# A change to a kernel

A Trainium2 kernel in Tile. Each change is traced through the code before it is run; then its result is given, and at the end why.

## The reference

~~~python
import math
import jax, jax.numpy as jnp
from jax import lax
import numpy as np
D_MODEL = 1024
BATCH = 1
SEQ = 256
DEPTH = 2
N_META = 16
N_MIXERS = 2
POOL_WINDOWS = (2, 4, 8, 16)
N_POOL_GROUPS = len(POOL_WINDOWS)
POOL_GROUP = D_MODEL // N_POOL_GROUPS
DIFF_HEAD_DIM = 64
DIFF_HEADS = D_MODEL // (2 * DIFF_HEAD_DIM)
D_FF = 256 * ((8 * D_MODEL // 3 + 255) // 256)
Q_BLOCK = 128
EPS = 1e-6
N_POOL_LAYERS = (DEPTH + 1) // 2
N_ATTN_LAYERS = DEPTH // 2
kernel_name = 'hybrid_pool_diffattn_macaron'
def rmsnorm(x, g):
    xf = x.astype(jnp.float32)
    y = xf * lax.rsqrt(jnp.mean(xf * xf, axis=-1, keepdims=True) + EPS)
    return (y * g.astype(jnp.float32)).astype(x.dtype)
def swiglu(h, w1, w3, w2):
    return (jax.nn.silu(h @ w1) * (h @ w3)) @ w2
def lambda_init_fn(layer_idx):
    return 0.8 - 0.6 * math.exp(-0.3 * layer_idx)
def causal_multiscale_pool(h, w, b, scale):
    bsz, L, D = h.shape
    hf = h.astype(jnp.float32)
    cs = jnp.pad(jnp.cumsum(hf, axis=1), ((0, 0), (1, 0), (0, 0)))
    hg = hf.reshape(bsz, L, N_POOL_GROUPS, POOL_GROUP)
    csg = cs.reshape(bsz, L + 1, N_POOL_GROUPS, POOL_GROUP)
    t = jnp.arange(L)
    pooled = []
    for g, win in enumerate(POOL_WINDOWS):
        lo = jnp.maximum(t + 1 - win, 0)
        cnt = (t + 1 - lo).astype(jnp.float32)
        pooled.append((csg[:, 1:, g] - csg[:, lo, g]) / cnt[None, :, None])
    pooled = jnp.stack(pooled, axis=2)
    diff = (pooled - hg).astype(h.dtype)
    y = jnp.einsum('blgc,gcd->blgd', diff, w) + b
    return y.reshape(bsz, L, D) * scale
def diff_attention(h, w_qkv, w_o, lq1, lk1, lq2, lk2, subln_g, lambda_init):
    bsz, L, D = h.shape
    H, d = DIFF_HEADS, DIFF_HEAD_DIM
    q, k, v = jnp.split(h @ w_qkv, 3, axis=-1)
    q = q.reshape(bsz, L, H, 2, d)
    k = k.reshape(bsz, L, H, 2, d)
    v = v.reshape(bsz, L, H, 2 * d)
    lam = (jnp.exp(jnp.sum(lq1.astype(jnp.float32) * lk1.astype(jnp.float32)))
           - jnp.exp(jnp.sum(lq2.astype(jnp.float32) * lk2.astype(jnp.float32)))
           + lambda_init)
    n_blk = -(-L // Q_BLOCK)
    Lp = n_blk * Q_BLOCK
    qb = jnp.pad(q, ((0, 0), (0, Lp - L), (0, 0), (0, 0), (0, 0)))
    qb = qb.reshape(bsz, n_blk, Q_BLOCK, H, 2, d).transpose(1, 0, 2, 3, 4, 5)
    key_pos = jnp.arange(L)
    neg = jnp.finfo(jnp.float32).min
    def block(args):
        qi, i = args
        s = jnp.einsum('bqhcd,bkhcd->bhcqk', qi, k).astype(jnp.float32) * (d ** -0.5)
        qpos = i * Q_BLOCK + jnp.arange(Q_BLOCK)
        mask = key_pos[None, :] <= qpos[:, None]
        p = jax.nn.softmax(jnp.where(mask, s, neg), axis=-1)
        a = p[:, :, 0] - lam * p[:, :, 1]
        return jnp.einsum('bhqk,bkhe->bqhe', a.astype(v.dtype), v)
    o = lax.map(block, (qb, jnp.arange(n_blk)))
    o = o.transpose(1, 0, 2, 3, 4).reshape(bsz, Lp, H, 2 * d)[:, :L]
    o = rmsnorm(o, subln_g) * (1.0 - lambda_init)
    return o.reshape(bsz, L, H * 2 * d) @ w_o
def setup_inputs(seed: int = 0) -> dict:
    key = jax.random.key(seed)
    ks = jax.random.split(key, 20)
    f32 = jnp.float32
    nrm = lambda k, s, sc: jax.random.normal(k, s, f32) * sc
    gain = lambda k, s: 1.0 + 0.02 * jax.random.normal(k, s, f32)
    NP, NA = N_POOL_LAYERS, N_ATTN_LAYERS
    return {
        'x': jax.random.normal(ks[0], (BATCH, SEQ, D_MODEL), f32),
        'meta_tokens': nrm(ks[1], (N_META, D_MODEL), 1.0),
        'ffn_norm_pre': gain(ks[2], (DEPTH, 2, D_MODEL)),
        'ffn_norm_post': gain(ks[3], (DEPTH, 2, D_MODEL)),
        'ffn_w1': nrm(ks[4], (DEPTH, 2, D_MODEL, D_FF), D_MODEL ** -0.5),
        'ffn_w3': nrm(ks[5], (DEPTH, 2, D_MODEL, D_FF), D_MODEL ** -0.5),
        'ffn_w2': nrm(ks[6], (DEPTH, 2, D_FF, D_MODEL), D_FF ** -0.5),
        'mix_norm_pre': gain(ks[7], (DEPTH, D_MODEL)),
        'mix_norm_post': gain(ks[8], (DEPTH, D_MODEL)),
        'pool_w': nrm(ks[9], (NP, N_POOL_GROUPS, POOL_GROUP, POOL_GROUP), POOL_GROUP ** -0.5),
        'pool_b': nrm(ks[10], (NP, N_POOL_GROUPS, POOL_GROUP), 0.01),
        'pool_scale': 1.0 + 0.1 * jax.random.normal(ks[11], (NP, D_MODEL), f32),
        'attn_w_qkv': nrm(ks[12], (NA, D_MODEL, 3 * D_MODEL), D_MODEL ** -0.5),
        'attn_w_o': nrm(ks[13], (NA, D_MODEL, D_MODEL), D_MODEL ** -0.5),
        'attn_lambda_q1': nrm(ks[14], (NA, DIFF_HEAD_DIM), 0.1),
        'attn_lambda_k1': nrm(ks[15], (NA, DIFF_HEAD_DIM), 0.1),
        'attn_lambda_q2': nrm(ks[16], (NA, DIFF_HEAD_DIM), 0.1),
        'attn_lambda_k2': nrm(ks[17], (NA, DIFF_HEAD_DIM), 0.1),
        'attn_subln': gain(ks[18], (NA, 2 * DIFF_HEAD_DIM)),
    }
def reference(x, meta_tokens, ffn_norm_pre, ffn_norm_post, ffn_w1, ffn_w3, ffn_w2,
              mix_norm_pre, mix_norm_post, pool_w, pool_b, pool_scale,
              attn_w_qkv, attn_w_o, attn_lambda_q1, attn_lambda_k1, attn_lambda_q2,
              attn_lambda_k2, attn_subln):
    bsz = x.shape[0]
    meta = jnp.broadcast_to(meta_tokens[None].astype(x.dtype), (bsz, N_META, x.shape[-1]))
    h = jnp.concatenate([meta, x], axis=1)
    for i in range(DEPTH):
        f = swiglu(rmsnorm(h, ffn_norm_pre[i, 0]), ffn_w1[i, 0], ffn_w3[i, 0], ffn_w2[i, 0])
        h = h + 0.5 * rmsnorm(f, ffn_norm_post[i, 0])
        hn = rmsnorm(h, mix_norm_pre[i])
        j = i // N_MIXERS
        if i % N_MIXERS == 0:
            m = causal_multiscale_pool(hn, pool_w[j], pool_b[j], pool_scale[j])
        else:
            m = diff_attention(hn, attn_w_qkv[j], attn_w_o[j], attn_lambda_q1[j],
                               attn_lambda_k1[j], attn_lambda_q2[j], attn_lambda_k2[j],
                               attn_subln[j], lambda_init_fn(i))
        h = h + rmsnorm(m, mix_norm_post[i])
        f = swiglu(rmsnorm(h, ffn_norm_pre[i, 1]), ffn_w1[i, 1], ffn_w3[i, 1], ffn_w2[i, 1])
        h = h + 0.5 * rmsnorm(f, ffn_norm_post[i, 1])
    return h[:, N_META:]
_drawn_inputs = setup_inputs
def setup_inputs(seed=0):
    import zlib
    import numpy as np
    out = dict(_drawn_inputs(seed))
    spreads = {}
    factors = {'ffn_norm_post': 3.119,
     'attn_lambda_q1': 200.0,
     'attn_subln': 200.0,
     'mix_norm_pre': 3.01,
     'mix_norm_post': 3.499}
    for name, (base, spread) in spreads.items():
        noise = np.random.default_rng([zlib.crc32(name.encode()), seed]).standard_normal(out[name].shape)
        drawn = base * np.exp(spread * noise) if base else spread * noise
        out[name] = __import__('jax').numpy.asarray(drawn.astype(out[name].dtype))
    for name, factor in factors.items():
        out[name] = (out[name] * factor).astype(out[name].dtype)
    return out
~~~

## The kernel

This version passes the check below. Parts that the changes do not touch are left out, as marked.

~~~python
import math
from contextlib import ExitStack
import concourse.bass as bass
import concourse.tile as tile
from concourse import mybir
from concourse._compat import with_exitstack
from concourse.masks import make_identity
F32 = mybir.dt.float32
F32R = mybir.dt.float32r
AF = mybir.ActivationFunctionType
ALU = mybir.AluOpType
ENG = mybir.EngineType
PSUM = bass.MemoryType.PSUM
P = 128
D = 1024
NK = D // P
NMETA = 16
SEQ = 256
L = NMETA + SEQ
FF = 2816
NB = FF // P
H = 8
HD = 64
EPS = 1e-6
WINDOWS = (2, 4, 8, 16)
NEG = -3.0e38
LAMBDA_INIT = 0.8 - 0.6 * math.exp(-0.3)
UNIT = 1024
W2_CUT = (8, 7, 7)
# ... lines 30 to 39 stand in the diff
C_ALL = 113
# ... lines 41 to 47 stand in the diff
        src, n = self.units[u][:2]
        self.raws[u] = self.raw_pool.tile([P, UNIT], F32, tag="raw", name="raw")
# ... lines 50 to 56 stand in the diff
        if u == len(self.units):
            return
# ... lines 59 to 64 stand in the diff
        hi = self.pool.tile([P, UNIT], F32R, tag="whi", name="whi", bufs=WT_BUFS + 1)
        self.nc.scalar.copy(out=hi[:, :n], in_=self.raws[u][:, :n])
        self.parts[u] = [hi, None]
    def split(self, count=1):
        for _ in range(count):
            u = self.done
            if u == len(self.units):
                return
            while self.highs <= min(u + 1, len(self.units) - 1):
# ... lines 74 to 79 stand in the diff
            hi = self.parts[u][0]
            self.nc.vector.tensor_tensor(lo[:, :n], raw[:, :n], hi[:, :n].bitcast(F32), ALU.subtract)
# ... lines 82 to 94 stand in the diff
def trunk(ctx, tc, ht, w13a, w13b, w2t, w2n, wqkva, wqkv, wo, wp, vec, lamv, mask, band, fix, gpost, out):
    nc = tc.nc
    ctx.enter_context(tc.manual_schedule(engines={ENG.PE, ENG.Activation, ENG.DVE, ENG.SP}))
    const = ctx.enter_context(tc.tile_pool(name="const", bufs=1))
    act = ctx.enter_context(tc.tile_pool(name="act", bufs=1))
    raw_pool = ctx.enter_context(tc.tile_pool(name="raw", bufs=RAW_BUFS))
    wt = ctx.enter_context(tc.tile_pool(name="wt", bufs=WT_BUFS))
    tmp = ctx.enter_context(tc.tile_pool(name="tmp", bufs=2))
    units = []
    early = ExitStack()
    bands = early.enter_context(tc.tile_pool(name="bands", bufs=1, side="right")).tile([P, 4, 672], F32R, name="bands")
    def up_units(i, b):
        return [(w13b[i, b - 3, c], 1024) for c in range(2)]
    def ffn_units(i):
        units.extend((w13a[i, k], 768) for k in range(NK))
        for b in range(3, NB):
            units.extend(up_units(i, b))
            if i == 0 and b % 4 == 0 and b < 20:
                units.append((band[:, b // 4 - 1], 672, bands[:, b // 4 - 1]))
        for j in range(NK):
            at = 0
            for m in W2_CUT:
# ... lines 117 to 123 stand in the diff
    units.extend((wqkv[hh, c], 1024) for hh in range(H - 2) for c in range(3))
    units.extend((wo[j], 1024) for j in range(NK))
    units.extend((w13a[3, k], 768) for k in range(NK))
    for b in range(3, NB):
        units.extend(up_units(3, b))
        units.append((w2n[b - 3], 1024))
    units.extend((w2n[b], 1024) for b in range(NB - 3, NB))
    w = Weights(nc, raw_pool, wt, units)
    h = [act.tile([P, L], F32, name=f"h{j}", tag=f"h{j}") for j in range(NK)]
    vt = const.tile([P, C_ALL], F32, name="vt")
    nc.scalar.dma_start(out=vt, in_=vec)
    for j in range(NK):
        nc.sync.dma_start(out=h[j], in_=ht[:, j, :])
        w.load_ahead(j + 1)
    ones = const.tile([P, P], F32, name="ones")
    nc.gpsimd.memset(ones, -0.5 / D)
    ones_e = const.tile([P, P], F32, name="ones_e")
    nc.gpsimd.memset(ones_e, -0.5 / P)
    eps_c = const.tile([P, 1], F32, name="eps_c")
    nc.gpsimd.memset(eps_c, EPS)
    zero_c = const.tile([P, 1], F32, name="zero_c")
    nc.gpsimd.memset(zero_c, 0.0)
    ident = const.tile([P, P], F32, name="ident")
    make_identity(nc, ident)
    dummy = const.tile([P, 1], F32, name="dummy")
    nc.scalar.activation(out=dummy, in_=eps_c, func=AF.Abs_reciprocal_sqrt)
    half = const.tile([P, 32], F32, name="half")
# ... lines 151 to 156 stand in the diff
    def mm3(out_ap, a, b, start, stop):
        nc.tensor.matmul(out_ap, lhsT=a[0], rhs=b[0], start=start, stop=False)
        nc.tensor.matmul(out_ap, lhsT=a[1], rhs=b[0], start=False, stop=False)
        nc.tensor.matmul(out_ap, lhsT=a[0], rhs=b[1], start=False, stop=stop)
    def wcol(parts, c, n=P):
        return parts[0][:, c:c + n], parts[1][:, c:c + n]
    def xcol(x, lo, hi):
        return x[0][:, lo:hi], x[1][:, lo:hi]
    def warm(bank, operand, count, n=256):
        idle = bank()
        for _ in range(count):
            nc.tensor.matmul(idle[:, :n], lhsT=operand[:, 0:P], rhs=operand[:, 0:n], start=True, stop=True)
    def newton(out, y, s, n, off):
        t = tmp.tile([P, L], F32, tag="nt", name="nt", bufs=1)[:, :n]
        nc.vector.tensor_tensor(t, y, y, ALU.mult)
        nc.vector.scalar_tensor_tensor(t, s, off, t, ALU.add, ALU.mult)
        nc.vector.scalar_tensor_tensor(out, t, 1.5, y, ALU.add, ALU.mult)
    def rsqrt_table(s, n, eps, tag, width=L):
        y = tmp.tile([P, width], F32, tag=f"ny{tag}", name="ny", bufs=1)[:, :n]
        nc.scalar.activation(out=y, in_=s, func=AF.Abs_reciprocal_sqrt, scale=-2.0, bias=eps_c if eps else zero_c)
        return y
    def rsqrt(s, n, eps, tag, width=L, ahead=None):
        y = rsqrt_table(s, n, eps, tag, width)
        if ahead is not None:
            table(ahead, y[:, 0:1])
        newton(y, y, s, n, -0.5 * EPS if eps else 0.0)
        return y
# ... lines 184 to 193 stand in the diff
            n = self.n
            for j, (a, b) in enumerate(self.post.ab):
                t = tmp.tile([P, L], F32, tag="rt", name="rt")
                nc.vector.tensor_tensor(t[:, :n], b[:, :n], self.post.y, ALU.mult)
# ... lines 198 to 241 stand in the diff
            nc.scalar.mul(out=hi, in_=h[j], mul=g)
# ... lines 243 to 253 stand in the diff
            self.sq = [None] * NK
# ... lines 255 to 271 stand in the diff
            n = self.n
            sq = tmp.tile([P, L], F32, tag="sq", name="sq", bufs=3)
            nc.scalar.activation(out=sq[:, :n], in_=y, func=AF.Square, scale=scale, bias=bias)
            self.sq[j] = sq
            if add and j < NK - 1:
                self.add(j)
        def add(self, j):
            n, sq = self.n, self.sq[j]
            if self.acc is None:
                self.acc = sq
            else:
                acc = tmp.tile([P, L], F32, tag="pacc", name="pacc")
                nc.vector.tensor_tensor(acc[:, :n], self.acc[:, :n], sq[:, :n], ALU.add)
                self.acc = acc
        def rms(self, bank, eps):
            n = self.n
            s = bank()
            nc.tensor.matmul(s[:, :n], lhsT=ones, rhs=self.acc[:, :n], start=True, stop=False)
            nc.tensor.matmul(s[:, :n], lhsT=ones, rhs=self.sq[NK - 1][:, :n], start=False, stop=True)
            self.s, self.off = s[:, :n], -0.5 * EPS if eps else 0.0
            self.y = rsqrt_table(self.s, n, eps, "r1")
# ... lines 293 to 299 stand in the diff
                for q, n in enumerate(spans):
                    nc.tensor.matmul(us[q][:, :n], lhsT=parts[k][a][:, q * P:(q + 1) * P], rhs=x[:, :n],
                                     start=start, stop=stop)
                start = False
        res.begin()
        ahead = sum(x is not None for x in res.hi)
# ... lines 306 to 322 stand in the diff
            self.parts = {}
        def scale(self, u1):
            a = tmp.tile([P, L], F32, tag="ua", name="ua", bufs=3)
            nc.vector.tensor_tensor(a[:, :self.n], u1[:, :self.n], self.r2[:, :self.n], ALU.mult)
            return a
        def silu(self, a):
# ... lines 329 to 331 left out
        def product(self, b, s, u3):
            n, name = self.n, f"{b}" if self.per_block else ""
            bufs = 1 if self.per_block else 5
            nc.vector.tensor_tensor(s[:, :n], u3[:, :n], s[:, :n], ALU.mult)
            hi = self.pool.tile([P, n], F32R, tag="ghi" + name, name="ghi", bufs=bufs)
            lo = self.pool.tile([P, n], F32R, tag="glo" + name, name="glo", bufs=bufs)
            nc.scalar.copy(out=hi, in_=s[:, :n])
            self.parts[b] = (hi, lo)
            self.left = (lo, s, hi)
        def low(self):
            lo, s, hi = self.left
            nc.vector.tensor_tensor(lo, s[:, :self.n], hi.bitcast(F32), ALU.subtract)
        def group(self, us):
            ss = [self.silu(self.scale(us[2 * b])) for b in range(3)]
            left = []
            for b in range(3):
                self.product(b, ss[b], us[2 * b + 1])
                left.append(self.left)
            w.refill(1)
            for self.left in left:
                self.low()
            w.refill(1)
    def ffn(i, res, ps, post):
        n = L
        def bank():
            return ps.tile([P, 512], F32, tag="bank", name="bank")
        with tc.tile_pool(name=f"ffn{i}", bufs=1, reuse_waits="tile") as gp:
# ... lines 359 to 365 stand in the diff
            gate = Gate(n, r2, gp, True)
            gate.group(us)
            for b in range(3, NB):
                u1, u3 = bank(), bank()
                for c, u in enumerate((u1, u3)):
                    parts = w.take()
                    for k in range(NK):
                        mm3(u[:, :n], wcol(parts, k * P), res.x[k], k == 0, k == NK - 1)
                    if c == 0:
                        s = gate.silu(gate.scale(u1))
                        w.refill(2)
                    else:
                        gate.product(b, s, u3)
                        w.refill(1)
                        gate.low()
            table(AF.Abs_reciprocal_sqrt, gate.s[:, 0:1])
            for j in range(NK):
                y = bank()
                b = 0
                for q, m in enumerate(W2_CUT):
                    parts = w.take()
                    for o in range(m):
                        mm3(y[:, :n], wcol(parts, o * P), gate.parts[b], b == 0, b == NB - 1)
                        b += 1
                    if j < NK - 1 or q == 0:
                        w.refill(2)
                post.squared(j, y[:, :n])
                if j < NK - 1:
                    post.scaled(j, y[:, :n])
                    post.first(j)
            post.rms(bank, False)
            post.scaled(NK - 1, y[:, :n])
    def pool_mix(res, ps, post):
        def bank():
            return ps.tile([P, 512], F32, tag="bank", name="bank")
        tok = ((0, P), (P, 2 * P), (2 * P, L))
        rows = (P, P, NMETA)
        z = [[bank() for _ in rows] for _ in range(2)]
# ... lines 404 to 464 stand in the diff
        lam_t, lp, ls = lam
        def bank():
            return bank_of[0]()
        o_parts = [None] * H
        st = {}
        def evac_q(hh, q):
            qf = ap.tile([P, SEQ], F32, tag="qf", name="qf", bufs=3)
            nc.vector.tensor_tensor(qf, q[:, :SEQ], st["r2"][:, :SEQ], ALU.mult)
            st[hh] = {"q": qf}
        def evac_k(hh, k):
            kf = ap.tile([P, L], F32, tag="kf", name="kf", bufs=3)
            nc.vector.tensor_tensor(kf[:, NMETA:], k[:, :SEQ], st["r2"][:, :SEQ], ALU.mult)
            nc.vector.tensor_tensor(kf[:, :NMETA], k[:, SEQ:L], st["r2"][:, SEQ:L], ALU.mult)
# ... lines 478 to 482 left out
        def scores(hh):
            qf, kf = st[hh]["q"], st[hh]["k"]
            out_s = []
            for c in range(2):
                rows = slice(c * HD, (c + 1) * HD)
                b = bank()
                nc.tensor.matmul(b[:, 0:144], lhsT=qf[rows, :P], rhs=kf[rows, :144], start=True, stop=True)
# ... lines 490 to 521 left out
        def softmax_mix(hh):
            es, sm = st[hh]["es"][0], st[hh]["sm"]
            nc.vector.reciprocal(sm, sm)
            at = []
# ... lines 526 to 532 left out
        def atrans(hh):
# ... lines 534 to 540 left out
            at = ap.tile([P, 3 * P], F32, tag="at", name="at")
# ... lines 542 to 545 left out
        def mix(hh):
            vh = st[hh]["vh"]
            at, am = st[hh]["at"]
# ... lines 549 to 552 left out
            sq = ap.tile([P, SEQ], F32, tag="osq", name="osq")
            nc.scalar.activation(out=sq, in_=o[:, :SEQ], func=AF.Square)
            st[hh]["o"] = (o, sq)
        def norm(hh):
            n = SEQ
            o, sq = st[hh]["o"]
            s = bank()
            nc.tensor.matmul(s[:, :n], lhsT=ones_e, rhs=sq, start=True, stop=True)
            y = ap.tile([P, SEQ], F32, tag="oy", name="oy")
            nc.scalar.activation(out=y, in_=s[:, :n], func=AF.Ln, scale=-2.0, bias=eps_c)
            nc.scalar.activation(out=y, in_=y, func=AF.Exp, scale=-0.5)
            st[hh]["n"] = (s, y)
        def scale_o(hh):
            n = SEQ
# ... lines 567 to 569 left out
            of = ap.tile([P, SEQ], F32, tag="of", name="of")
            nc.vector.scalar_tensor_tensor(of, o[:, :SEQ], subg, y, ALU.mult, ALU.mult)
            hi = ap.tile([P, SEQ], F32R, tag=f"ohi{hh}", name="ohi", bufs=1)
            lo = ap.tile([P, SEQ], F32R, tag=f"olo{hh}", name="olo", bufs=1)
            nc.scalar.copy(out=hi, in_=of)
            nc.vector.tensor_tensor(lo, of, hi.bitcast(F32), ALU.subtract)
            o_parts[hh] = (hi, lo)
        us = [bank() for _ in range(6)]
        spans = [SEQ, L, L] * 2
        s2 = bank()
        nc.vector.memset(s2[:, 300:303], 0.0)
        def sums():
            nc.tensor.matmul(s2[:, :L], lhsT=ones, rhs=res.acc, start=True, stop=True)
# ... lines 583 to 589 stand in the diff
        nc.vector.tensor_tensor(lp, lam_t[:, 0::2, :], lam_t[:, 1::2, :], ALU.mult)
        nc.vector.tensor_reduce(ls, lp, mybir.AxisListType.X, ALU.add)
        nc.scalar.activation(out=ls, in_=ls, func=AF.Exp)
        nc.vector.tensor_tensor(nlam, ls[:, 1:2], ls[:, 0:1], ALU.subtract)
        nc.vector.tensor_scalar(nlam, nlam, -LAMBDA_INIT, None, ALU.add)
        for hh in range(2):
            evac_q(hh, us[3 * hh])
            evac_k(hh, us[3 * hh + 1])
            evac_v(hh, us[3 * hh + 2])
        def project(c):
            n = SEQ if c == 0 else L
            b = bank()
            parts = w.take()
            for k in range(NK):
                mm3(b[:, :n], wcol(parts, k * P), xcol(res.x[k], 0, n), k == 0, k == NK - 1)
            return b
        evac_q(2, project(0))
        w.refill(1)
# ... lines 608 to 617 left out
        w.refill(1)
# ... lines 619 to 622 left out
        w.refill(2)
# ... lines 624 to 626 left out
        ready = ()
        for hh in range(3, H):
            q = project(0)
            for m in ready:
                scale_o(m)
            evac_q(hh, q)
# ... lines 633 to 641 stand in the diff
            w.refill(2)
            evac_v(hh, project(2))
            for m in ready:
                mix(m)
            sb = scores(hh)
            vtrans(hh)
# ... lines 648 to 653 left out
        softmax_mix(H - 1)
        return o_parts, (atrans, mix, norm, scale_o)
    def attn_out(o_parts, steps, pu, py, post, bank_of):
        atrans, mix, norm, scale_o = steps
        bank_of[0] = lambda: pu.tile([P, 512], F32, tag="u", name="u")
        n = SEQ
        ys, parts = [], []
        for j in range(4):
            ys.append(py.tile([P, 512], F32, tag="y", name="y"))
            parts.append(w.take())
        def heads(j, lo, hi):
            for hh in range(lo, hi):
                mm3(ys[j][:, :n], wcol(parts[j], hh * P), o_parts[hh], hh == 0, hh == H - 1)
# ... lines 667 to 678 left out
        for lo in (5, 6):
            for j in range(4):
                heads(j, lo, lo + 1)
        w.refill(2, held=4)
        for j in range(NK):
            if j >= 4:
                ys.append(py.tile([P, 512], F32, tag="y", name="y"))
                parts.append(w.take())
                heads(j, 0, 7)
            heads(j, 7, 8)
            post.squared(j, ys[j][:, :n])
            if j < NK - 1:
                post.scaled(j, ys[j][:, :n])
                post.first(j)
                w.refill(1, held=max(0, 3 - j))
            if j == 5:
                table(AF.Abs_reciprocal_sqrt, post.bt[5][:, 0:1])
        post.rms(bank_of[0], True)
        post.scaled(NK - 1, ys[NK - 1][:, :n])
    def last_ffn(res, fp, pu, py):
        n = SEQ
# ... lines 700 to 703 left out
        gp = fp.tile([P, D], F32, name="gp")
        nc.sync.dma_start(out=gp, in_=gpost)
        us = [ubank() for _ in range(4)] + [ybank() for _ in range(2)]
        s2 = ybank()
        def sums():
            nc.tensor.matmul(s2[:, :n], lhsT=ones, rhs=res.acc[:, :n], start=True, stop=True)
# ... lines 710 to 716 stand in the diff
        gate = Gate(n, r2, fp, False)
        gate.group(us)
        gs = gate.parts
        hn = [fp.tile([P, D], F32, name=f"hn{t}", tag=f"hn{t}") for t in range(2)]
        def down(b):
            parts = w.take()
            g = gs.pop(b)
            for t in range(2):
                for d in range(2):
                    mm3(ys[t][d], xcol(g, t * P, (t + 1) * P), wcol(parts, d * 512, 512), b == 0, b == NB - 1)
        for b in range(3, NB):
            u1, u3 = ybank() if b == 3 else ubank(), ubank()
            for c, u in enumerate((u1, u3)):
                parts = w.take()
                for k in range(NK):
                    mm3(u[:, :n], wcol(parts, k * P), xcol(res.x[k], 0, n), k == 0, k == NK - 1)
                if c == 0:
                    s = gate.silu(gate.scale(u1))
                    w.refill(2)
                else:
                    gate.product(b, s, u3)
                    w.refill(1)
                    gate.low()
            if b == 3:
                ys = [[ybank(), ybank()] for _ in range(2)]
# ... lines 742 to 750 left out
        last = [(w.take(), gs.pop(b)) for b in range(NB - 3, NB)]
        for t in range(2):
# ... lines 753 to 755 left out
            o = fp.tile([P, D], F32, tag="o", name="o", bufs=2)
            for d in range(2):
                y = ys[t][d]
                for q, (parts, g) in enumerate(last):
                    mm3(y, xcol(g, t * P, (t + 1) * P), wcol(parts, d * 512, 512), False, q == 2)
                nc.scalar.activation(out=junk, in_=y, func=AF.Square, scale=1.0 / 32.0, accum_out=ms[:, d:d + 1])
                if d == 0:
                    part = fp.tile([P, 1], F32, tag="part", name="part", bufs=2)
                    nc.vector.tensor_tensor(part, ms[:, 0:1], epsb[:, t:t + 1], ALU.add)
                else:
# ... lines 766 to 768 left out
                    nc.scalar.activation(out=r, in_=ms[:, 1:2], func=AF.Abs_reciprocal_sqrt, bias=part)
                    nc.vector.tensor_scalar(v, ms[:, 1:2], part, -0.5, ALU.add, ALU.mult)
                c = slice(d * 512, (d + 1) * 512)
                nc.vector.scalar_tensor_tensor(yg[:, c], y, 0.5, gp[:, c], ALU.mult, ALU.mult)
            nc.vector.scalar_tensor_tensor(q, r, r, v, ALU.mult, ALU.mult)
            nc.vector.scalar_tensor_tensor(r, q, 1.5, r, ALU.add, ALU.mult)
            for q, (c0, c1) in enumerate(((0, 512), (512, 768), (768, 1024))):
                nc.vector.scalar_tensor_tensor(o[:, c0:c1], yg[:, c0:c1], r, hn[t][:, c0:c1], ALU.mult, ALU.add)
                (nc.scalar if t and q == 1 else nc.sync).dma_start(out=out[t, :, c0:c1], in_=o[:, c0:c1])
    nc.vector.tensor_scalar(half, vt[:, C_FPOST:C_FPOST + 32], 0.5, None, ALU.mult)
# ... lines 779 to 802 stand in the diff
        nc.sync.dma_start(out=mask_t, in_=mask)
        lam_t = ap.tile([P, 4, HD], F32, name="lam_t", bufs=1)
        nc.sync.dma_start(out=lam_t, in_=lamv)
        lp = ap.tile([P, 2, HD], F32, name="lp", bufs=1)
        ls = ap.tile([P, 2], F32, name="ls", bufs=1)
        nlam = ap.tile([P, 1], F32, name="nlam", bufs=1)
        bank_of = [lambda: ps.tile([P, 512], F32, tag="bank", name="bank")]
        o_parts, steps = attention(res, ap, mask_t, nlam, (lam_t, lp, ls), bank_of)
    with tc.tile_pool(name="pu", bufs=4, space=PSUM, reuse_waits="tile") as pu, \
            tc.tile_pool(name="py", bufs=4, space=PSUM, reuse_waits="tile") as py:
        attn_out(o_parts, steps, pu, py, post, bank_of)
        late.close()
        with tc.tile_pool(name="ffn3", bufs=1, reuse_waits="tile") as fp:
            last_ffn(Residual(post, C_FPRE + 24), fp, pu, py)
# ... lines 817 to 857 left out
def kernel(**inputs):
# ... lines 859 to 865 left out
    for name, a in laid.items():
        arrays[f"in_{name}"] = a
        args.append(nc.dram_tensor(f"in_{name}", a.shape, mybir.dt.from_np(a.dtype), kind="ExternalInput").ap())
    args.append(nc.dram_tensor("out_0", (2, P, D), F32, kind="ExternalOutput").ap())
# ... lines 870 to 874 left out
~~~

## The check

Each version is built for the chip and then run in the instruction-level simulator with its race detector on. The run must end, and the outputs must be finite and agree with the reference within bounds. A version can fail by a data race, a semaphore race, a deadlock, NaN or inf, wrong values, a read of memory that it has not written, or a refusal by the build. The simulator fills memory that was never written with NaN and refuses most reads of bytes that still belong to an earlier tile. Tile gives a tile its slot at its first write; tiles of one tag take their slots in the order in which the code first writes them, while other ready work may be reordered; a deadlock over slots is found when the kernel is built. The race detector takes semaphore waits and drains, with what follows from them, as order. Queue order serves between TensorE's matmuls and transposes, except in the row-tile case below; on another engine it does not order a compute instruction's write after an earlier compute instruction's read, whatever the distance. It also counts as data races, when nothing orders them, two engines on one PSUM bank and 32-partition quadrant, reads included; two matmuls from different row tiles of one tiling mode into one bank and quadrant; and two Pool instructions in which different Q7 cores both read or both write the same 16 partitions, the cores being counted from each operand's start partition. A wait on an engine's compute instruction covers its earlier compute instructions. Most reads of SBUF or PSUM bytes last written under another tensor's name are refused, padding included.

## Change 1, to the kernel above

~~~diff
--- before.py
+++ after.py
@@ -30,10 +30,16 @@
 RAW_BUFS = 6
 WT_BUFS = 8
 SLACK = 1
-EARLY = 3
-AHEAD = 1
-WARM = 3
-ROT = 0
+LATE = 2
+AHEAD = (0, 1, 1, 1, 1)
+ORDER = [(0, 1, 2, 3, 4, 5, 6, 7)] * 5
+WARM = 24
+WARM0 = 16
+WARM2 = 16
+WARM3 = 0
+EARLY = 4
+MACT = 0
+EVAC = ((0, 0, 512), (1, 0, 512))
 REFILL_POOL = (6, 7)
 REFILL = [[0, 0, 0, 0, 1, 1, 2, 2]] * 5
 C_FPRE, C_FPOST, C_MPRE, C_MPOST, C_PB, C_PS, C_SUB = 0, 32, 64, 80, 96, 104, 112
@@ -41,7 +47,7 @@
 class Weights:
     def __init__(self, nc, raw_pool, pool, units):
         self.nc, self.raw_pool, self.pool, self.units = nc, raw_pool, pool, units
-        self.raws, self.parts = {}, {}
+        self.raws, self.parts, self.whole = {}, {}, []
         self.loaded = self.highs = self.done = self.used = 0
     def _load(self):
         u = self.loaded
@@ -50,7 +56,8 @@
         self.nc.sync.dma_start(out=self.raws[u][:, :n], in_=src)
         self.loaded += 1
     def load_ahead(self, upto=10 ** 9):
-        while self.loaded < min(len(self.units), self.done + RAW_BUFS, upto):
+        first = min(self.whole + [self.done])
+        while self.loaded < min(len(self.units), first + RAW_BUFS, upto):
             self._load()
     def _high(self):
         u = self.highs
@@ -59,6 +66,8 @@
         self.load_ahead()
         n = self.units[u][1]
         self.highs += 1
+        if self.units[u][2:] == (None,):
+            return
         if len(self.units[u]) > 2:
             self.nc.scalar.copy(out=self.units[u][2], in_=self.raws[u][:, :n])
             return
@@ -74,6 +83,9 @@
                 self._high()
             raw, n = self.raws.pop(u), self.units[u][1]
             self.done += 1
+            if self.units[u][2:] == (None,):
+                self.whole.append(u)
+                self.parts[u] = raw
             if len(self.units[u]) > 2:
                 continue
             lo = self.pool.tile([P, UNIT], F32R, tag="wlo", name="wlo")
@@ -82,13 +94,16 @@
             self.parts[u][1] = lo
             self.load_ahead()
     def take(self):
-        while len(self.units[self.used]) > 2:
+        while len(self.units[self.used]) > 2 and self.units[self.used][2] is not None:
             self.used += 1
         u = self.used
         while self.done <= u:
             self.split()
         self.used += 1
         return self.parts.pop(u)
+    def release(self):
+        self.whole = []
+        self.load_ahead()
     def refill(self, limit=1, held=0):
         self.split(max(0, min(limit, self.used - held + WT_BUFS - SLACK - self.done)))
 @with_exitstack
@@ -117,7 +132,7 @@
                 units.append((w2t[i, j, :, at * P:(at + m) * P], m * P))
                 at += m
     ffn_units(0)
-    units.extend((wp[u], 1024) for u in range(2))
+    units.extend((wp[u], 1024, None) for u in range(2))
     ffn_units(1)
     ffn_units(2)
     units.extend((wqkva[k], 768) for k in range(NK))
@@ -151,6 +166,7 @@
     pbs = const.tile([P, NK], F32, name="pbs")
     psg = const.tile([P, NK], F32, name="psg")
     subg = const.tile([P, 1], F32, name="subg")
+    pfirst = const.tile([P, 2 * NK], F32, name="pfirst")
     pbg = const.tile([P, NK], F32, name="pbg")
     fix_t = const.tile([P, 4, NMETA], F32, name="fix_t")
     nc.gpsimd.dma_start(out=fix_t, in_=fix)
@@ -184,10 +200,11 @@
     def table(func, src):
         nc.scalar.activation(out=dummy, in_=src, func=func)
     class Residual:
-        def __init__(self, post, gcol):
-            self.post, self.g = post, gcol
+        def __init__(self, post, gcol, whole=False):
+            self.post, self.g, self.whole = post, gcol, whole
+            self.t = self.sq = None
             self.n = post.n if post else L
-            self.sq = [None] * NK
+            self.acc = None
             self.x = [None] * NK
             self.hi = [None] * NK
         def begin(self):
@@ -198,44 +215,47 @@
                 self.hi[j] = act.tile([P, L], F32R, tag=f"xhi{j}", name="xhi")
                 nc.vector.tensor_tensor(self.hi[j][:, :n], a[:, :n], t[:, :n], ALU.add)
             self.post.refine()
-            self.product(0)
         def product(self, j):
             n = self.n
             t = tmp.tile([P, L], F32, tag="rt", name="rt")
             nc.vector.tensor_tensor(t[:, :n], self.post.bt[j][:, :n], self.post.r[:, :n], ALU.mult)
             self.t = t
-        def tile(self, j):
+        def tile(self, j, after=None):
+            if self.t is None:
+                self.product(j)
             n, g = self.n, vt[:, self.g + j:self.g + j + 1]
             hj = h[j][:, :n]
             nc.vector.tensor_tensor(hj, hj, self.t[:, :n], ALU.add)
             hi = self.hi[j]
             if hi is None:
-                hi = act.tile([P, L], F32R, tag=f"xhi{j}", name="xhi")
+                hi = act.tile([P, L], F32 if self.whole else F32R, tag=f"xhi{j}", name="xhi")
                 nc.scalar.mul(out=hi[:, :n], in_=hj, mul=g)
             sq = tmp.tile([P, L], F32, tag="rsq", name="rsq", bufs=3)
             nc.scalar.activation(out=sq[:, :n], in_=hj, func=AF.Square)
-            self.sq[j] = sq
-            if j < NK - 1:
-                self.product(j + 1)
-            if j:
-                self.square(j - 1)
-            lo = act.tile([P, L], F32R, tag=f"xlo{j}", name="xlo")
-            nc.vector.scalar_tensor_tensor(lo[:, :n], hj, g, hi[:, :n].bitcast(F32), ALU.mult, ALU.subtract)
-            if j == NK - 1:
-                self.square(j)
+            self.t = None
+            if after is not None:
+                self.product(after)
+                self.flush()
+            self.sq = sq
+            lo = None
+            if not self.whole:
+                lo = act.tile([P, L], F32R, tag=f"xlo{j}", name="xlo")
+                nc.vector.scalar_tensor_tensor(lo[:, :n], hj, g, hi[:, :n].bitcast(F32), ALU.mult, ALU.subtract)
+            if after is None:
+                self.flush()
             self.x[j] = (hi, lo)
-        def square(self, j):
-            n = self.n
-            if j == 0:
+        def flush(self):
+            n, sq, self.sq = self.n, self.sq, None
+            if self.acc is None or sq is None:
+                self.acc = sq
                 return
             acc = tmp.tile([P, L], F32, tag="acc", name="acc")
-            prev = self.sq[0] if j == 1 else self.acc
-            nc.vector.tensor_tensor(acc[:, :n], prev[:, :n], self.sq[j][:, :n], ALU.add)
+            nc.vector.tensor_tensor(acc[:, :n], self.acc[:, :n], sq[:, :n], ALU.add)
             self.acc = acc
     class Start(Residual):
         def begin(self):
             pass
-        def tile(self, j):
+        def tile(self, j, after=None):
             hi = act.tile([P, L], F32R, tag=f"xhi{j}", name="xhi")
             lo = act.tile([P, L], F32R, tag=f"xlo{j}", name="xlo")
             g = vt[:, self.g + j:self.g + j + 1]
@@ -243,11 +263,11 @@
             nc.vector.scalar_tensor_tensor(lo, h[j], g, hi.bitcast(F32), ALU.mult, ALU.subtract)
             sq = tmp.tile([P, L], F32, tag="rsq", name="rsq", bufs=3)
             nc.scalar.activation(out=sq, in_=h[j], func=AF.Square)
-            self.sq[j] = sq
+            self.sq = sq
             self.x[j] = (hi, lo)
-            self.square(j)
+            self.flush()
     class Post:
-        def __init__(self, n, gains, next_gain, ahead=AHEAD):
+        def __init__(self, n, gains, next_gain, ahead):
             self.n, self.gains, self.next, self.ahead, self.acc = n, gains, next_gain, ahead, None
             self.ab = []
             self.bt = [None] * NK
@@ -255,17 +275,27 @@
         def first(self, j):
             if j >= self.ahead:
                 return
-            n, g = self.n, vt[:, self.next + j:self.next + j + 1]
+            self.old(j)
+            n = self.n
+            b = act.tile([P, L], F32, tag=f"xhi{j}", name="b")
+            nc.scalar.mul(out=b[:, :n], in_=self.bt[j][:, :n], mul=vt[:, self.next + j:self.next + j + 1])
+            self.ab[j][1] = b
+        def old(self, j):
+            n = self.n
             a = act.tile([P, L], F32, tag=f"xlo{j}", name="a")
+            nc.scalar.mul(out=a[:, :n], in_=h[j][:, :n], mul=vt[:, self.next + j:self.next + j + 1])
+            self.ab.append([a, None])
+        def new(self, j, y, gain, bias):
             b = act.tile([P, L], F32, tag=f"xhi{j}", name="b")
-            nc.scalar.mul(out=a[:, :n], in_=h[j][:, :n], mul=g)
-            nc.scalar.mul(out=b[:, :n], in_=self.bt[j][:, :n], mul=g)
-            self.ab.append((a, b))
-        def scaled(self, j, y, bias=None):
+            nc.scalar.activation(out=b[:, :self.n], in_=y, func=AF.Identity, scale=gain, bias=bias)
+            self.ab[j][1] = b
+        def scaled(self, j, y, bias=None, vector=False):
             self.bt[j] = act.tile([P, L], F32, tag=f"bt{j}", name="bt")
             o, g = self.bt[j][:, :self.n], self.gains[:, j:j + 1]
             if bias is None:
                 nc.scalar.mul(out=o, in_=y, mul=g)
+            elif vector:
+                nc.vector.tensor_scalar(o, y, g, bias, ALU.mult, ALU.add)
             else:
                 nc.scalar.activation(out=o, in_=y, func=AF.Identity, scale=g, bias=bias)
         def squared(self, j, y, scale=1.0, bias=0.0, add=True):
@@ -293,7 +323,7 @@
         def refine(self):
             self.r = tmp.tile([P, L], F32, tag="r1", name="r1", bufs=1)
             newton(self.r[:, :self.n], self.y, self.s, self.n, self.off)
-    def first_blocks(res, us, spans, sums, refill):
+    def first_blocks(res, us, spans, sums, refill, order):
         parts = {}
         def go(k, pairs, start=False, stop=False):
             for a, x in pairs:
@@ -306,17 +336,21 @@
         for k in range(ahead):
             parts[k] = w.take()
             go(k, [(0, res.hi[k]), (1, res.hi[k])], start=k == 0)
-        for k in range(NK):
-            res.tile(k)
+        for i, k in enumerate(order):
+            last = i == NK - 1
+            res.tile(k, None if last else order[i + 1])
             hi, lo = res.x[k]
             if k >= ahead:
                 parts[k] = w.take()
                 go(k, [(0, hi)], start=k == 0)
-                if k == NK - 1:
+                if last:
                     sums()
                 go(k, [(1, hi)])
-            go(k, [(0, lo)], stop=k == NK - 1)
-            w.refill(refill[k])
+            elif last:
+                sums()
+            go(k, [(0, lo)], stop=last)
+            left = [t for t in range(ahead) if t not in order[:i + 1]]
+            w.refill(refill[i], held=len(parts) - left[0] if left else 0)
     class Gate:
         def __init__(self, n, r2, pool, per_block):
             self.n, self.r2, self.pool, self.per_block = n, r2, pool, per_block
@@ -359,7 +393,7 @@
             us = [bank() for _ in range(6)]
             s2 = bank()
             first_blocks(res, us, [n] * 6,
-                         lambda: nc.tensor.matmul(s2[:, :n], lhsT=ones, rhs=res.acc, start=True, stop=True), REFILL[i])
+                         lambda: nc.tensor.matmul(s2[:, :n], lhsT=ones, rhs=res.acc, start=True, stop=True), REFILL[i], ORDER[i])
             r2 = rsqrt(s2[:, :n], n, True, "r2", ahead=AF.Silu)
             post.acc = tmp.tile([P, L], F32, tag="pacc", name="pacc")
             nc.vector.tensor_scalar(post.acc, s2[:, :n], -0.5 * EPS, -2.0 * EPS * D / P, ALU.add, ALU.mult)
@@ -404,61 +438,69 @@
         sums = bank()[:, 0:3]
         idle = bank()
         nc.vector.memset(sums, 0.0)
+        warm(lambda: idle, bands[:, 0], WARM0)
         res.begin()
         def inner(g, kc):
             for ti, m in enumerate(rows):
-                x = xcol(res.x[2 * g + kc], *tok[ti])
-                mm3(z[g // 2][ti][:m, (g % 2) * 256:(g % 2 + 1) * 256], x,
-                    wcol(parts, ((g % 2) * 2 + kc) * 256, 256), kc == 0, kc == 1)
+                nc.tensor.matmul(z[g // 2][ti][:m, (g % 2) * 256:(g % 2 + 1) * 256],
+                                 lhsT=res.x[2 * g + kc][0][:, tok[ti][0]:tok[ti][1]],
+                                 rhs=wraw[:, ((g % 2) * 2 + kc) * 256:((g % 2) * 2 + kc + 1) * 256],
+                                 start=kc == 0, stop=kc == 1)
         for j in range(NK):
-            res.tile(j)
+            res.tile(j, j + 1 if j < NK - 1 else None)
             if j % 4 == 0:
-                parts = w.take()
-            inner(j // 2, 0) if j % 2 == 0 else None
-            if j == NK - 1:
-                for ti, m in enumerate(rows):
-                    nc.tensor.matmul(sums[:m, ti:ti + 1], lhsT=res.acc[:, tok[ti][0]:tok[ti][1]], rhs=ones[:, 0:1],
-                                     start=True, stop=True)
-            inner(j // 2, 1) if j % 2 else None
-            warm(lambda: idle, parts[0], WARM)
+                wraw = w.take()
+            if j < NK - LATE:
+                inner(j // 2, j % 2)
+        for ti, m in enumerate(rows):
+            nc.tensor.matmul(sums[:m, ti:ti + 1], lhsT=res.acc[:, tok[ti][0]:tok[ti][1]], rhs=ones[:, 0:1],
+                             start=True, stop=True)
+        for j in range(post.ahead):
+            post.old(j)
+        for j in range(NK - LATE, NK):
+            inner(j // 2, j % 2)
         r2 = rsqrt(sums, 3, True, "rc", 3)
-        warm(lambda: idle, parts[0], 24)
+        warm(lambda: idle, bands[:, 0], WARM)
+        w.release()
         with tc.tile_pool(name="poolw", bufs=1, reuse_waits="tile") as pw:
-            zs = []
-            for q in range(2):
-                row = []
-                for ti, m in enumerate(rows):
-                    zhi = pw.tile([P, 512], F32R, tag=f"zhi{q}{ti}", name="zhi")
-                    zlo = pw.tile([P, 512], F32R, tag=f"zlo{q}{ti}", name="zlo")
-                    nc.scalar.mul(out=zhi[:m], in_=z[q][ti][:m], mul=r2[:m, ti:ti + 1])
-                    nc.vector.scalar_tensor_tensor(zlo[:m], z[q][ti][:m], r2[:m, ti:ti + 1], zhi[:m].bitcast(F32),
-                                                   ALU.mult, ALU.subtract)
-                    row.append((zhi, zlo))
-                zs.append(row)
+            zs = [[pw.tile([P, D], F32R, tag=f"zhi{ti}", name="zhi"), pw.tile([P, D], F32R, tag=f"zlo{ti}", name="zlo")]
+                  for ti in range(2)]
+            zm = pw.tile([P, D], F32, tag="zm", name="zm")
+            for q, c0, c1 in EVAC:
+                at = slice(q * 512 + c0, q * 512 + c1)
+                for ti in range(2):
+                    hi, lo = zs[ti]
+                    nc.scalar.mul(out=hi[:, at], in_=z[q][ti][:, c0:c1], mul=r2[:, ti:ti + 1])
+                    nc.vector.scalar_tensor_tensor(lo[:, at], z[q][ti][:, c0:c1], r2[:, ti:ti + 1],
+                                                   hi[:, at].bitcast(F32), ALU.mult, ALU.subtract)
+                (nc.scalar if MACT else nc.vector).mul(out=zm[:NMETA, at], in_=z[q][2][:NMETA, c0:c1], mul=r2[:NMETA, 2:3]) if MACT else nc.vector.tensor_scalar(zm[:NMETA, at], z[q][2][:NMETA, c0:c1], r2[:NMETA, 2:3], None, ALU.mult)
             ys = []
             for j in range(NK):
                 y = bank()
                 ys.append(y)
                 g = j // 2
-                c = (j % 4) * P
-                for ti, m in enumerate(rows):
-                    at, n = ((P, L), (0, SEQ), (400, L))[ti]
+                c = slice(j * P, (j + 1) * P)
+                for ti in range(2):
+                    at, n = ((P, L), (0, SEQ))[ti]
                     for part in range(2):
-                        nc.tensor.matmul(y[:, :n], lhsT=zs[j // 4][ti][part][:m, c:c + P], rhs=bands[:m, g, at:at + n],
-                                         start=ti == 0 and part == 0, stop=ti == 2 and part == 1)
+                        nc.tensor.matmul(y[:, :n], lhsT=zs[ti][part][:, c], rhs=bands[:, g, at:at + n],
+                                         start=ti == 0 and part == 0, stop=False)
+                nc.tensor.matmul(y[:, :L], lhsT=zm[:NMETA, c], rhs=bands[:NMETA, g, 400:400 + L].bitcast(F32),
+                                 start=False, stop=True)
                 nc.vector.tensor_tensor(y[:, SEQ:L], y[:, SEQ:L], fix_t[:, g, :], ALU.mult)
                 post.squared(j, y[:, :L], vt[:, C_PS + j:C_PS + j + 1], pbs[:, j:j + 1], add=False)
                 if j:
                     post.add(j - 1)
-                if j < EARLY:
-                    post.scaled(j, y[:, :L], pbg[:, j:j + 1])
-                if j < EARLY:
-                    post.first(j)
+                if 0 < j <= EARLY:
+                    post.scaled(j - 1, ys[j - 1][:, :L], pbg[:, j - 1:j], True)
                 if j in REFILL_POOL:
                     w.refill(1)
-            warm(bank, zs[0][0][0], 36)
-            post.rms(bank, True)
-            warm(bank, zs[0][0][0], 16)
+            for j in range(post.ahead):
+                post.new(j, ys[j][:, :L], pfirst[:, j:j + 1], pfirst[:, NK + j:NK + j + 1])
+            s = bank()
+            warm(lambda: s, zs[0][0], WARM2)
+            post.rms(lambda: s, True)
+            warm(lambda: s, zs[0][0], WARM3)
             for j in range(EARLY, NK):
                 post.scaled(j, ys[j][:, :L], pbg[:, j:j + 1])
     def attention(res, ap, mask_t, nlam, lam, bank_of):
@@ -583,7 +625,7 @@
             for ti, m in enumerate((P, P, NMETA)):
                 nc.tensor.matmul(s2[:m, 300 + ti:301 + ti], lhsT=res.acc[:, ti * P:ti * P + m], rhs=ones[:, 0:1],
                                  start=True, stop=True)
-        first_blocks(res, us, spans, sums, REFILL[3])
+        first_blocks(res, us, spans, sums, REFILL[3], ORDER[3])
         st["r2"] = rsqrt(s2[:, :L], L, True, "r2")
         st["rc"] = rsqrt(s2[:, 300:303], 3, True, "rc", 3)
         nc.scalar.preload_act_table_set("natural_log_exp_and_others")
@@ -633,9 +675,6 @@
             w.refill(1)
             softmax_mix(hh - 1)
             evac_k(hh, project(1))
-            if hh == H - 1:
-                for _ in range(ROT):
-                    bank()
             ready = mixed[hh]
             for m in ready:
                 atrans(m)
@@ -710,7 +749,7 @@
             for t in range(2):
                 nc.tensor.matmul(s2[:, 300 + t:301 + t], lhsT=res.acc[:, t * P:(t + 1) * P], rhs=ones[:, 0:1],
                                  start=True, stop=True)
-        first_blocks(res, us, [n] * 6, sums, REFILL[4])
+        first_blocks(res, us, [n] * 6, sums, REFILL[4], ORDER[4])
         r2 = rsqrt(s2[:, :n], n, True, "r2", ahead=AF.Silu)
         epsb = fp.tile([P, 2], F32, name="epsb")
         nc.vector.tensor_scalar(epsb, s2[:, 300:302], -0.5 * EPS, -2.0 * EPS, ALU.add, ALU.mult)
@@ -779,24 +818,26 @@
     mp0, mp1 = C_MPOST, C_MPOST + NK
     with tc.tile_pool(name="ps", bufs=8, space=PSUM) as ps:
         warm(lambda: ps.tile([P, 512], F32, tag="bank", name="bank"), ones, 11, P)
-        post = Post(L, half[:, 0:8], C_MPRE, 0)
+        post = Post(L, half[:, 0:8], C_MPRE, AHEAD[0])
         ffn(0, Start(None, C_FPRE), ps, post)
         nc.vector.tensor_tensor(pbs, vt[:, C_PB:C_PB + NK], vt[:, C_PS:C_PS + NK], ALU.mult)
         nc.vector.tensor_tensor(psg, vt[:, C_PS:C_PS + NK], vt[:, mp0:mp1], ALU.mult)
         nc.vector.tensor_tensor(pbg, pbs, vt[:, mp0:mp1], ALU.mult)
+        nc.vector.tensor_tensor(pfirst[:, :NK], psg, vt[:, C_FPRE + 8:C_FPRE + 16], ALU.mult)
+        nc.vector.tensor_tensor(pfirst[:, NK:], pbg, vt[:, C_FPRE + 8:C_FPRE + 16], ALU.mult)
         nc.vector.tensor_scalar(subg, vt[:, C_SUB:C_SUB + 1], 1.0 - LAMBDA_INIT, None, ALU.mult)
-        res = Residual(post, C_MPRE)
-        post = Post(L, psg, C_FPRE + 8)
+        res = Residual(post, C_MPRE, whole=True)
+        post = Post(L, psg, C_FPRE + 8, AHEAD[1])
         pool_mix(res, ps, post)
         early.close()
         res = Residual(post, C_FPRE + 8)
-        post = Post(L, half[:, 8:16], C_FPRE + 16)
+        post = Post(L, half[:, 8:16], C_FPRE + 16, AHEAD[2])
         ffn(1, res, ps, post)
         res = Residual(post, C_FPRE + 16)
-        post = Post(L, half[:, 16:24], C_MPRE + 8)
+        post = Post(L, half[:, 16:24], C_MPRE + 8, AHEAD[3])
         ffn(2, res, ps, post)
         res = Residual(post, C_MPRE + 8)
-        post = Post(SEQ, vt[:, mp1:mp1 + NK], C_FPRE + 24)
+        post = Post(SEQ, vt[:, mp1:mp1 + NK], C_FPRE + 24, AHEAD[4])
         late = ExitStack()
         ap = late.enter_context(tc.tile_pool(name="attn", bufs=2, reuse_waits="tile"))
         mask_t = ap.tile([P, L], F32, name="mask_t", bufs=1)
~~~

### Trace

1. Inventory, in the diff's order.
   - Constants: per-phase `AHEAD`, `ORDER`, the warm counts, `EARLY = 4`, `EVAC`.
   - `Weights`: a list `whole`, units marked `(src, n, None)` that stay raw, a load window based on `min(self.whole + [self.done])`, and `release()`.
   - `wp` units become raw; a const tile `pfirst` [P, 16] is added.
   - `Residual`: a `whole` flag, `tile(j, after)`, and `flush()` in place of `square(j)`; `sq` is now one tile, not a list.
   - `Start` follows the same form.
   - `Post`: `first` is split into `old` and `new`; `scaled` gets a vector path.
   - `first_blocks`: an order argument, `sums()` also under `elif last`, and a `held` count.
   - `pool_mix`: plain F32 inner matmuls, the last two tiles late, z tiles regrouped as `zhi{ti}`, `zlo{ti}`, `zm`, warm matmuls on `bands`.
   - Callers pass the new arguments; the `ROT` loop goes.

2. Load window. Call the first `wp` unit u0. Can a split reach a unit whose raw was never loaded? In `ffn(0)`, at j = 7, q = 0, the take leaves `used = u0-2`, and `refill(2)` caps `done` at u0-2+8-1 = u0+5. No refill follows for q = 1, 2. Splitting u0+4 needs `_high(u0+5)`, hence `loaded` = u0+6. The window gives `first + RAW_BUFS` = u0+6, exactly enough. Raws u0 to u0+5 fill the six slots. In `pool_mix` both takes find `done > u`, and no refill comes before `w.release()`. The count fits.

3. After release, `done` can be u0+5, so loads u0+6 to u0+10 reuse the slots of u0 to u0+4. Units u0 and u0+1 are read last by `inner`, which is written before the release; the others are already split. The SP loads therefore wait only on work issued earlier, and no cycle appears.

4. `take()` now skips only units whose third entry is not None, so band units are still skipped and `wp` units are returned. `_high` returns early for `(None,)`, and `split` stores `self.parts[u] = raw` before `continue`. This matches `wraw = w.take()`.

5. Whole tiles and operand types. `hi` is `F32 if self.whole` and `wraw` is F32, so both matmul operands are F32. `wraw` is taken at j = 0 and 4. With `LATE = 2`, j = 0..5 run in the loop, and j = 6, 7 afterwards use the second unit. Groups 0, 1, 2, 3 run one after another, so the `start` of group 1 clears bits in its bank only after group 0 has ended. The Trainium skill's PSUM page says that such a clear removes bits and leaves data, so finished columns survive.

6. Warm operands: `bands[:, 0]` is written over all 672 columns by the unit added at b = 4 of `ffn(0)`. `idle` is never read.

7. Banks: six z banks, `sums` and `idle` make eight. The eight `y` tiles take those slots after the evacuations. The ninth, `s = bank()`, takes y1's slot, since y0 is held until `new(0)`. The accesses of y1 (its matmuls, the `fix_t` multiply, `squared`, `scaled(1)` at j = 2) all come before `warm(lambda: s, ...)`. `scaled` covers 0..3 in the loop and 4..7 at the end, so all eight are done.

8. Evacuation: `EVAC` has two 512-column pieces and fills all 1024 columns of `zhi`, `zlo` and of rows 0..15 of `zm`. The final matmul reads only `zm[:NMETA, c]` and a bitcast band. `MACT = 0` selects the vector `tensor_scalar` reading one PSUM input, which is legal. Space falls from 24 KiB to 20 KiB in `poolw`.

9. `pfirst`: `psg` and `pbg` times `vt[C_FPRE+8..]` are computed on DVE after both sources are. `new` then yields (y·psg + pbg)·g, the same value as the old `b`. `old(0)` follows every `res.tile`, so it reads the updated `h[0]`; its slot `xlo0` belonged to the operand of `ffn(0)`, whose matmuls precede it.

10. `first_blocks`: the orders are the identity and `ahead` is 1 at most, so `last` always falls in the `k >= ahead` branch, and `left` is empty from i = 0. `held` is 0.

11. Does `Residual.acc` still hold all eight squares? The lines are:
   `if after is not None:` / `self.product(after)` / `self.flush()` and then `self.sq = sq`, with, at the end, `if after is None:` / `self.flush()`.
   The first `flush()` stands inside the `if`.
   - Tile 0 (after 1): flush finds `sq` None and `acc` None; `acc` stays None. Then `self.sq` = sq0.
   - Tile 1 (after 2): flush sets `acc` = sq0; `self.sq` = sq1.
   - Tile 2 (after 3): `acc` = sq0+sq1; `self.sq` = sq2.
   - Tile 4 (after 5): `acc` = sq0+..+sq3; `self.sq` = sq4.
   - Tile 6 (after 7): `acc` = sq0+..+sq5; `self.sq` = sq6.
   - Tile 7 (after None): the conditional flush is skipped, and `self.sq = sq` replaces sq6 with sq7. The closing flush adds sq7.
   The result is sq0+..+sq5+sq7. Tile 6 is lost.

12. Can another line add sq6? The removed code did `if j: self.square(j - 1)` on every tile and `self.square(j)` on the last, so at j = 7 it added both 6 and 7. In the new code `flush` is the only writer of `acc`, and it takes only the current `self.sq`. `sums()` reads `res.acc` alone. Nothing restores the missing term. `Start.tile` flushes after each tile and is complete, so `ffn(0)` is right.

13. Size of the error. Every `Residual` (pool mix, ffn 1, ffn 2, attention, last ffn) divides by the root of about 7/8 of the true sum, so normalised activations are about 7 % too large. The following RMS norm hides most of that in the linear pool. It does not hide it in `silu`, nor in attention: q and k each grow about 7 %, so scores grow about 14 %, with `mix_norm_pre` scaled by 3.01 making them several units wide. Softmax weights change visibly, and `mix_norm_post` scaled by 3.499 carries that into `h`. The values stay finite, since the sum is still positive.

14. The dropped sq6 tile is written and simply never read; its `rsq` slot frees after the write, so no deadlock comes from it.

15. Weighing: the loads, slots, banks and operand types traced above close without a build failure or race. The lost square is certain on every schedule and touches five of the six norms before a block. The forecast is a run that ends with finite but wrong outputs.

Verdict before the run: it gives wrong values (chance of passing: 3 in 100).

### Result

The version gave wrong values.

~~~text
output 0 (1, 256, 1024): relative error 7.093e-02 (under 2e-2 is asked for); farthest at (0, 172, 594): -4.678781509399414 for -1.5463736057281494
~~~

## Trying a fix

Step 11 found this fault. The relative error 7.093e-02 against 2e-2, farthest at (0, 172, 594), fits sq6 missing from `Residual.acc`. The first `self.flush()` must also run when `after` is None; `Start.tile` and `Post.add` show no such slip.

~~~diff
--- before.py
+++ after.py
@@ -236,5 +236,5 @@
             if after is not None:
                 self.product(after)
-                self.flush()
+            self.flush()
             self.sq = sq
             lo = None
~~~

On tile 7 the moved `self.flush()` adds sq6 before `self.sq = sq`, and the closing flush adds sq7, so `acc` holds all eight squares. Tiles 0 to 6 keep their order. One more `acc` tile is written per norm; its two slots still suffice, since each sum reads only its predecessor. The simulated run already ended without a race, so the remaining risk is a second numerical fault hidden under the first, for instance in the regrouped pool. Chance of passing: 93 in 100.

The patched version passed the check.

The run confirms that flushing on every tile brings the outputs within bounds, with no race or deadlock reported. It gives no error value and tests no other hunk alone; the patched version was not run on a chip. The patch cures the fault: the missing square is now added. No part of the change is given up, and the next `self.product(after)` still precedes the flush.

## Why change 1 failed

The deciding rule comes from the code: a pending value must be consumed before it is replaced. Before the change, `self.sq` was a list indexed by `j`, so a later tile could not overwrite an earlier square; a single variable has no such protection. A chip would compute the same seven-term sum, since the fault is in the instructions emitted.

The trace in hindsight. The forecast of finite but wrong values was right. Steps 11 and 12 decided it, and the patched version bears them out: moving one call was enough to pass. In step 13, "several units wide" is an estimate from the factor 3.01, not a measured number, and how much each block adds to the error was not run. The patched version passed with the rest of the change in place, which supports the closing of the load, slot and bank doubts in steps 2 to 7 as far as this check reaches.

To carry over. When an accumulation is deferred by one step through a single pending variable, check on every path through the loop body, the trip that has no successor included, that the pending value is added before it is overwritten, and that the last value is added as well.
